# A change to a kernel

A Trainium2 kernel in raw Bass. Each change is traced through the code before it is run; then its result is given, and at the end why.

## The inputs

From the reference program:

~~~python
D_MODEL = 1024
BATCH = 1
SEQ = 2048
DEPTH = 1
N_META = 16
HEAD_DIM = 64
N_Q_HEADS = 8
N_KV_HEADS = 2
GROUP = N_Q_HEADS // N_KV_HEADS
ATTN_W = N_Q_HEADS * HEAD_DIM
KV_W = N_KV_HEADS * HEAD_DIM
CONV_W = D_MODEL - ATTN_W
IN_W = ATTN_W + 2 * KV_W + 2 * CONV_W
WINDOW = 128
BLOCK = 128
CONV_K = 31
CONV_PAD = CONV_K // 2
N_EXPERTS = 32
TOP_K = 4
D_FF = D_MODEL
SWIGLU_LIMIT = 7.0
SWIGLU_ALPHA = 1.702
RMS_EPS = 1e-6
LN_EPS = 1e-5
NEG_INF = -1e30
kernel_name = 'hymba_conformer_swa_moe_encoder_layer'
_drawn_inputs = setup_inputs
def setup_inputs(seed: int = 0) -> dict:
    key = jax.random.key(seed)
    ks = jax.random.split(key, 20)
    f = jnp.float32
    nrm = lambda k, s, sc: jax.random.normal(k, s, f) * sc
    return {
        'x': nrm(ks[0], (BATCH, SEQ, D_MODEL), 1.0),
        'meta_tokens': nrm(ks[1], (N_META, D_MODEL), 1.0),
        'norm1_g': 1.0 + nrm(ks[2], (DEPTH, D_MODEL), 0.02),
        'w_in': nrm(ks[3], (DEPTH, D_MODEL, IN_W), D_MODEL ** -0.5),
        'q_norm_g': 1.0 + nrm(ks[4], (DEPTH, HEAD_DIM), 0.02),
        'k_norm_g': 1.0 + nrm(ks[5], (DEPTH, HEAD_DIM), 0.02),
        'attn_sink': nrm(ks[6], (DEPTH, N_Q_HEADS), 0.5),
        'dw_w': nrm(ks[7], (DEPTH, CONV_K, 1, CONV_W), CONV_K ** -0.5),
        'dw_b': nrm(ks[8], (DEPTH, CONV_W), 0.02),
        'conv_ln_g': 1.0 + nrm(ks[9], (DEPTH, CONV_W), 0.02),
        'conv_ln_b': nrm(ks[10], (DEPTH, CONV_W), 0.02),
        'w_out': nrm(ks[11], (DEPTH, D_MODEL, D_MODEL), D_MODEL ** -0.5),
        'norm2_g': 1.0 + nrm(ks[12], (DEPTH, D_MODEL), 0.02),
        'router_w': nrm(ks[13], (DEPTH, D_MODEL, N_EXPERTS), D_MODEL ** -0.5),
        'router_b': nrm(ks[14], (DEPTH, N_EXPERTS), 0.01),
        'w_gate_up': nrm(ks[15], (DEPTH, N_EXPERTS, D_MODEL, 2 * D_FF), D_MODEL ** -0.5),
        'b_gate_up': nrm(ks[16], (DEPTH, N_EXPERTS, 2 * D_FF), 0.02),
        'w_down': nrm(ks[17], (DEPTH, N_EXPERTS, D_FF, D_MODEL), D_FF ** -0.5),
        'b_down': nrm(ks[18], (DEPTH, N_EXPERTS, D_MODEL), 0.02),
    }
def setup_inputs(seed=0):
    import zlib
    import numpy as np
    out = dict(_drawn_inputs(seed))
    spreads = {}
    factors = {'q_norm_g': 3.853,
     'k_norm_g': 4.099,
     'attn_sink': 137.625,
     'b_gate_up': 5.484,
     'b_down': 6.321}
    for name, (base, spread) in spreads.items():
        noise = np.random.default_rng([zlib.crc32(name.encode()), seed]).standard_normal(out[name].shape)
        drawn = base * np.exp(spread * noise) if base else spread * noise
        out[name] = __import__('jax').numpy.asarray(drawn.astype(out[name].dtype))
    for name, factor in factors.items():
        out[name] = (out[name] * factor).astype(out[name].dtype)
    return out
~~~

## The kernel

This version passes the check below. Parts that the changes do not touch are left out, as marked.

~~~python
from contextlib import ExitStack
import concourse.bass as bass
from concourse import mybir
F32 = mybir.dt.float32
F32R = mybir.dt.float32r
I32 = mybir.dt.int32
U32 = mybir.dt.uint32
ALU = mybir.AluOpType
ACT = mybir.ActivationFunctionType
AX_X = mybir.AxisListType.X
ds = bass.ds
P = 128
D = 1024
KD = D // P
SEQ = 2048
META = 16
L = META + SEQ
TILES = SEQ // P
HEAD = 64
N_Q = 8
N_KV = 2
GROUP = N_Q // N_KV
ATTN = N_Q * HEAD
KV = N_KV * HEAD
QK = ATTN + KV
CONV = D - ATTN
CC = CONV // P
IN_W = ATTN + 2 * KV + 2 * CONV
TAPS = 31
PAD = 16
BAND = 3 * P
KEYS = META + BAND
EXPERTS = 32
TOP = 4
FF = D
PASS = 384
REGION = -(-SEQ // PASS) * PASS
SLOTS = EXPERTS * REGION
ROWS = SEQ * TOP
PT = PASS // P
WIDTHS = list(range(192, PASS + 1, 32))
MAX_PASSES = (SEQ * TOP + EXPERTS * (PASS - 1)) // PASS
TABLE = 64
RMS_EPS = 1e-6
LN_EPS = 1e-5
NEG = -1e30
LIMIT = 7.0
ALPHA = 1.702
# ... lines 49 to 54 left out
    def __init__(self, eng, sem):
        self.eng, self.sem, self.base, self.n = eng, sem, 0, 0
    def begin(self, base):
        self.base, self.n = base, 0
# ... lines 59 to 80 left out
def build(nc, a, out, stop=None):
    k = Kernel()
    k.nc, k.a, k.out = nc, a, out
    k.hn = nc.dram_tensor("hn_rows", [SEQ, D], F32, kind="Internal").ap()
    k.h2 = nc.dram_tensor("h2_rows", [SEQ, D], F32, kind="Internal").ap()
    k.slot_list = nc.dram_tensor("slot_list", [SLOTS, 2], I32, kind="Internal").ap()
    k.y = [nc.dram_tensor(f"expert_rows{s}", [ROWS, D // 2], F32, kind="Internal").ap() for s in range(2)]
    k.table = nc.dram_tensor("pass_table", [TABLE, 4], I32, kind="Internal").ap()
    with ExitStack() as whole:
        k.ident = whole.enter_context(nc.sbuf_tensor("ident", [P, P], F32))
        k.eps = whole.enter_context(nc.sbuf_tensor("eps", [P, 2], F32))
        k.gates = whole.enter_context(nc.sbuf_tensor("gates", [P, TILES, TOP], F32))
        k.count = whole.enter_context(nc.sbuf_tensor("count", [P, EXPERTS], F32))
        k.tab = whole.enter_context(nc.sbuf_tensor("tab", [1, TABLE * 4], I32))
        with ExitStack() as front:
            def keep(name, shape, dt=F32):
                return front.enter_context(nc.sbuf_tensor(name, shape, dt))
            k.qT = keep("qT", [P, GROUP, SEQ])
            k.conv = keep("conv", [P, CC, L])
            with ExitStack() as mixer:
                def keep2(name, shape, dt=F32):
                    return mixer.enter_context(nc.sbuf_tensor(name, shape, dt))
# ... lines 103 to 121 left out
def project(k):
    nc, a = k.nc, k.a
    PAIR = 2 * P
    ITERS = 1 + SEQ // PAIR
    with ExitStack() as ctx:
        def sb(name, shape, dt=F32):
            return ctx.enter_context(nc.sbuf_tensor("project_" + name, shape, dt))
        def sem(name):
            return ctx.enter_context(nc.semaphore("project_" + name))
# ... lines 131 to 148 left out
        tp = ctx.enter_context(nc.psum_tensor("project_tp", [P, 2, 512], F32))
        q_ps = ctx.enter_context(nc.psum_tensor("project_q_ps", [P, ATTN], F32))
        kv_ps = ctx.enter_context(nc.psum_tensor("project_kv_ps", [P, 512], F32))
        u_ps = ctx.enter_context(nc.psum_tensor("project_u_ps", [P, CC, 2, PAIR], F32))
# ... lines 153 to 180 left out
        def rows(n, s):
            return a["meta_tokens"] if isinstance(n, int) and n == 0 else x[ds((n - 1) * PAIR + s * P, P), :]
        with nc.Block() as block:
            @block.sync
            def _(sp):
                def load(n, s, w):
                    wait(sp, xn_turned, 2 * (n - 1) + s + 1)
                    sp.dma_start(x_rows[s][0:w, :], rows(n, s)).then_inc(x_loaded[s], 16)
                for s in range(2):
                    load(0, s, META)
                for kk in range(KD):
                    sp.dma_start(w_in[:, kk, :], w_view[:, kk, :]).then_inc(w_loaded, 16)
                with sp.Fori(1, ITERS) as n:
                    for s in range(2):
                        load(n, s, P)
            @block.gpsimd
            def _(pool):
                pool.memset(k.eps[:, 0:1], RMS_EPS).then_inc(eps_ready, 1)
                pool.memset(k.eps[:, 1:2], LN_EPS).then_inc(eps_ready, 1)
                pool.memset(k.ident[:, :], 0.0).then_inc(ident_zeroed, 1)
                pool.wait_ge(ident_zeroed, 1)
                pool.affine_select(out=k.ident[:, :], in_=k.ident[:, :], compare_op=ALU.not_equal,
                                   fill=1.0, base=0, pattern=[[-1, P]], channel_multiplier=1) \
                    .then_inc(ident_ready, 1)
                pool.memset(hc[:, :, 0:PAD], 0.0).then_inc(pads_ready, 1)
                pool.memset(hc[:, :, PAD + L:], 0.0).then_inc(pads_ready, 1)
                pool.memset(k.kT[:, :], 0.0).then_inc(pads_ready, 1)
                pool.memset(k.v[:, :, :], 0.0).then_inc(pads_ready, 1)
# ... lines 209 to 406 left out
def attend(k):
    nc, a = k.nc, k.a
    with ExitStack() as ctx:
        def sb(name, shape, dt=F32):
            return ctx.enter_context(nc.sbuf_tensor("attend_" + name, shape, dt))
        def sem(name):
            return ctx.enter_context(nc.semaphore("attend_" + name))
# ... lines 414 to 431 left out
        s_ps = ctx.enter_context(nc.psum_tensor("attend_s_ps", [P, GROUP, 512], F32))
        pt_ps = ctx.enter_context(nc.psum_tensor("attend_pt_ps", [P, 2, 512], F32))
        o_ps = ctx.enter_context(nc.psum_tensor("attend_o_ps", [P, ATTN], F32))
        ot_ps = ctx.enter_context(nc.psum_tensor("attend_ot_ps", [P, ATTN], F32))
# ... lines 436 to 454 left out
        BLOCKS = TILES
        with nc.Block() as block:
            @block.sync
            def _(sp):
                sp.wait_ge(empty_made, 2)
                sp.dma_start(k.slot_list.rearrange("(p n) two -> p (n two)", p=P),
                             empty[:, :, :].rearrange("p n two -> p (n two)")).then_inc(empty_stored, 16)
                sp.wait_ge(empty_stored, 16)
            @block.gpsimd
            def _(pool):
                pool.memset(empty[:, :, 0:1], 0).then_inc(empty_made, 1)
                pool.memset(empty[:, :, 1:2], ROWS).then_inc(empty_made, 1)
                pool.memset(dist_i[:, 0:META], 0).then_inc(dist_made, 1)
                pool.iota(dist_i[:, META:], pattern=[[1, BAND]], base=-P, channel_multiplier=-1) \
                    .then_inc(dist_made, 1)
                def stage(b):
                    wait(pool, scores_ready, 2 * b)
                    pool.tensor_copy(q_block[:, :, :], k.qT[:, :, ds(b * P, P)]).then_inc(q_staged, 1)
                    pool.tensor_copy(k_band[:, :], k.kT[:, ds(b * P + META, BAND)]).then_inc(q_staged, 1)
                stage(0)
                with pool.Fori(1, BLOCKS) as b:
                    stage(b)
# ... lines 477 to 534 left out
            def _(act):
                act.dma_start(sink[:, :], a["attn_sink"][0:1, :].to_broadcast([P, N_Q])).then_inc(sink_loaded, 16)
                def exps(g, u):
                    act.wait_ge(top_ready, 2 * u + 2)
                    wait(act, probs_turned, GROUP * (u - 1))
                    for i in range(GROUP):
                        nc.scalar.activation(probs[g][:, i, :], scores[g][:, i, :], ACT.Exp,
                                             bias=neg_top[g][:, i:i + 1],
                                             accum_out=total[g][:, i:i + 1]).then_inc(probs_ready, 1)
                    nc.scalar.activation(sink_exp[g][:, :], sink_gap[g][:, :], ACT.Exp).then_inc(exp_done, 1)
                def copies(u):
                    for i in range(0, GROUP, 2):
                        h = u * GROUP + i
                        act.wait_ge(probs_turned, h + 1)
                        wait(act, pT_used, h - 1)
                        nc.scalar.activation(pT[0][:, 0:BAND], pt_ps[:, 0, 0:BAND], ACT.Copy)
                        nc.scalar.activation(pT[0][0:META, BAND:512], pt_ps[0:META, 0, BAND:512], ACT.Copy) \
                          .then_inc(pT_ready[0], 1)
                def store(b):
                    act.wait_ge(o_turned, b + 1)
                    nc.scalar.activation(k.qT[:, :, ds(b * P, P)], ot_ps[:, :].rearrange("p (i t) -> p i t", t=P),
                                         ACT.Copy).then_inc(o_stored, 1)
                act.sem_inc(o_stored, 1)
                exps(0, 0)
                exps(1, 1)
                copies(0)
                with act.Fori(1, BLOCKS) as b:
                    exps(0, 2 * b)
                    copies(2 * b - 1)
                    exps(1, 2 * b + 1)
                    copies(2 * b)
                    store(b - 1)
                copies(2 * BLOCKS - 1)
                store(BLOCKS - 1)
            @block.vector
            def _(dve):
# ... lines 571 to 627 left out
                FIRST, CHAIN = 6, 8
# ... lines 629 to 636 left out
def conv_norm(k):
    nc, a = k.nc, k.a
    SPAN = 512
    with ExitStack() as ctx:
        def sb(name, shape, dt=F32):
            return ctx.enter_context(nc.sbuf_tensor("conv_norm_" + name, shape, dt))
        def sem(name):
            return ctx.enter_context(nc.semaphore("conv_norm_" + name))
# ... lines 645 to 650 left out
        mean_ps = ctx.enter_context(nc.psum_tensor("conv_norm_mean_ps", [P, 2, SPAN], F32))
        var_ps = ctx.enter_context(nc.psum_tensor("conv_norm_var_ps", [P, 2, SPAN], F32))
# ... lines 653 to 663 left out
        def z(i, c=None):
            at = ds(META + i * SPAN, SPAN)
            return k.conv[:, :, at] if c is None else k.conv[:, c, at]
# ... lines 667 to 669 left out
            def _(pool):
                pool.memset(ones[:, :], 1.0 / CONV).then_inc(ones_ready, 1)
            @block.tensor
            def _(pe):
                pe.wait_ge(ones_ready, 1)
                def mean(i, par, m):
                    for c in range(CC):
                        mm = nc.tensor.matmul(mean_ps[:, par, :], ones[:, :], z(i, c), start=c == 0, stop=c == CC - 1)
                    mm.then_inc(mean_ready, 1)
                def variance(i, par, m):
                    pe.wait_ge(squared, i + 1)
                    for c in range(CC):
                        mm = nc.tensor.matmul(var_ps[:, par, :], ones[:, :], side[par][:, c, :],
                                              start=c == 0, stop=c == CC - 1)
                    mm.then_inc(var_ready, 1)
                for i in range(spans):
                    if i < 2:
                        mean(i, i % 2, i // 2)
                for i in range(spans):
                    variance(i, i % 2, i // 2)
                    if i + 2 < spans:
                        pe.wait_ge(centred, i + 1)
                        mean(i + 2, i % 2, i // 2)
            @block.scalar
            def _(act):
                act.dma_start(gain[:, :], a["conv_ln_g"]).then_inc(small_loaded, 16)
                act.dma_start(shift[:, :], a["conv_ln_b"]).then_inc(small_loaded, 16)
                act.wait_ge(small_loaded, 32)
                def square(i):
                    act.wait_ge(centred, i + 1)
                    wait(act, swished, i - 1)
                    nc.scalar.activation(side[i % 2][:, :, :], z(i), ACT.Square).then_inc(squared, 1)
                def sigmoid(i):
                    act.wait_ge(scaled, i + 1)
                    for c in range(CC):
                        nc.scalar.activation(side[i % 2][:, c, :], z(i, c), ACT.Sigmoid, scale=gain[:, c:c + 1],
                                             bias=shift[:, c:c + 1]).then_inc(sigmoid_ready, 1)
                def deviation(i):
                    act.wait_ge(var_ready, i + 1)
                    wait(act, scaled, i - 1)
                    nc.scalar.activation(root[i % 2][:, :], var_ps[:, i % 2, :], ACT.Sqrt, bias=k.eps[:, 1:2]) \
                      .then_inc(root_ready, 1)
                square(0)
                for i in range(spans):
                    if i + 1 < spans:
                        square(i + 1)
                    deviation(i)
                    sigmoid(i)
            @block.vector
            def _(dve):
                chain = Chain(dve, vec_chain)
                dve.wait_ge(small_loaded, 32)
                def centre(i):
                    dve.wait_ge(mean_ready, i + 1)
                    nc.vector.tensor_tensor(z(i), z(i), mean_ps[:, i % 2, :].unsqueeze(1).to_broadcast([P, CC, SPAN]),
                                            ALU.subtract).then_inc(centred, 1)
                def scale(i):
                    dve.wait_ge(root_ready, i + 1)
                    chain.after(nc.vector.reciprocal(inv[i % 2][:, :], root[i % 2][:, :]))
                    nc.vector.tensor_tensor(z(i), z(i), inv[i % 2][:, :].unsqueeze(1).to_broadcast([P, CC, SPAN]),
                                            ALU.mult).then_inc(scaled, 1)
                def swish(i):
                    dve.wait_ge(sigmoid_ready, CC * (i + 1))
                    for c in range(CC):
                        ins = nc.vector.tensor_scalar(z(i, c), z(i, c), gain[:, c:c + 1], shift[:, c:c + 1],
                                                      ALU.mult, ALU.add)
                    chain.after(ins)
                    nc.vector.tensor_tensor(z(i), z(i), side[i % 2][:, :, :], ALU.mult).then_inc(swished, 1)
                centre(0)
                for i in range(spans):
                    if i + 1 < spans:
                        centre(i + 1)
                    scale(i)
                    swish(i)
def route(k):
    nc, a = k.nc, k.a
    with ExitStack() as ctx:
        def sb(name, shape, dt=F32):
            return ctx.enter_context(nc.sbuf_tensor("route_" + name, shape, dt))
        def two(name, shape, dt=F32):
            return [sb(f"{name}{s}", shape, dt) for s in range(2)]
        def sem(name):
            return ctx.enter_context(nc.semaphore("route_" + name))
        def sem2(name):
            return [sem(f"{name}{s}") for s in range(2)]
# ... lines 755 to 759 left out
        before = sb("before", [P, P])
# ... lines 761 to 797 left out
        op_ps = ctx.enter_context(nc.psum_tensor("route_op_ps", [P, D], F32))
        tp_ps = ctx.enter_context(nc.psum_tensor("route_tp_ps", [P, KD, P], F32))
        gb_ps = ctx.enter_context(nc.psum_tensor("route_gb_ps", [P, D], F32))
        lg_ps = ctx.enter_context(nc.psum_tensor("route_lg_ps", [P, 512], F32))
        rk_ps = ctx.enter_context(nc.psum_tensor("route_rk_ps", [P, 512], F32))
# ... lines 803 to 836 left out
        with nc.Block() as block:
            @block.sync
            def _(sp):
                for g in range(N_KV):
                    sp.dma_start(w_out[g * HEAD:(g + 1) * HEAD, 0:GROUP, :], w_attn[g]).then_inc(w_loaded, 16)
                sp.dma_start(w_out[:, GROUP:, :], w_conv).then_inc(w_loaded, 16)
                def load(t, par, m):
                    wait(sp, h2_ready, t - 1)
                    sp.dma_start(x_t[par][:, :], x[ds(t * P, P), :]).then_inc(x_loaded[par], 16)
                def store_hn(t, par, m):
                    sp.wait_ge(hn_ready, t + 1)
                    sp.dma_start(k.hn[ds(t * P, P), :], hn[par][:, :]).then_inc(hn_stored[par], 16)
                def store_h2(t, par, m):
                    sp.wait_ge(h2b_ready, t + 1)
                    sp.dma_start(k.h2[ds(t * P, P), :], h2b[par][:, :]).then_inc(h2b_stored[par], 16)
                def nothing(t, par, m):
                    pass
                pipeline(sp, TILES, [load, store_hn, nothing, store_h2])
                for s in range(2):
                    sp.wait_ge(hn_stored[s], 16 * (TILES // 2))
                    sp.wait_ge(h2b_stored[s], 16 * (TILES // 2))
            @block.gpsimd
            def _(pool):
                pool.memset(ones[:, :], 1.0).then_inc(made, 1)
                pool.iota(col_i[:, :], pattern=[[1, EXPERTS]], base=0, channel_multiplier=0).then_inc(made, 1)
                pool.iota(token_i[:, :], pattern=[[0, 1]], base=0, channel_multiplier=1).then_inc(made, 1)
                pool.iota(choice_i[:, :], pattern=[[1, TOP]], base=0, channel_multiplier=0).then_inc(made, 1)
                pool.wait_ge(made, 4)
                pool.affine_select(out=before[:, :], in_=ones[:, :], compare_op=ALU.is_gt, fill=0.0, base=0,
                                   pattern=[[1, P]], channel_multiplier=-1).then_inc(made_masks, 1)
                def stage(t, par, m):
                    wait(pool, proj_ready, t - 1)
                    pool.tensor_copy(mixed[par][:, 0:GROUP, :], k.qT[:, :, ds(t * P, P)]).then_inc(staged, 1)
                    pool.tensor_copy(mixed[par][:, GROUP:, :], k.conv[:, :, ds(t * P + META, P)]).then_inc(staged, 1)
                def nothing(t, par, m):
                    pass
                def scatter(t, par, m):
                    pool.wait_ge(placed, t + 1)
                    pool.sem_inc(scatter_begun, 1)
                    for j in range(TOP):
                        pool.indirect_dma_start(
                            k.slot_list, bass.IndirectOffsetOnAxis(ap=place_i[par][:, j:j + 1], axis=0),
                            tile_entry[par][:, j, :], None).then_inc(scattered[par], 16)
                pipeline(pool, TILES, [stage, nothing, scatter])
                for s in range(2):
                    pool.wait_ge(scattered[s], 16 * TOP * (TILES // 2))
            @block.scalar
            def _(act):
                act.dma_start(rw[:, :, :], a["router_w"][0].rearrange("(k p) e -> p k e", p=P)).then_inc(small_loaded, 16)
                act.dma_start(rb[:, :], a["router_b"][0:1, :].to_broadcast([P, EXPERTS])).then_inc(small_loaded, 16)
                act.dma_start(g2[:, :], a["norm2_g"][0:1, :].to_broadcast([P, D])).then_inc(small_loaded, 16)
                act.dma_start(b_down[:, :], a["b_down"][0]).then_inc(small_loaded, 16)
                def square(t, par, m):
                    act.wait_ge(h2_ready, t + 1)
                    wait(act, ss_ready, t)
                    nc.scalar.activation(squares[:, :], h2[par][:, :], ACT.Square, accum_out=ss[par][:, :]) \
                      .then_inc(ss_ready, 1)
                    act.wait_ge(ss_ready, t + 1)
                    nc.scalar.activation(root[par][:, :], ss[par][:, :], ACT.Sqrt, scale=1.0 / D,
                                         bias=k.eps[:, 0:1]).then_inc(root_ready, 1)
                def router(t, par, m):
                    act.wait_ge(hn_turned, t + 1)
                    wait(act, router_ready, t)
                    nc.scalar.activation(hnT[:, :, :], tp_ps[:, :, :], ACT.Copy).then_inc(hnT_ready, 1)
                    act.wait_ge(best_ready, t + 1)
                    nc.scalar.activation(powers[par][:, :], best[par][:, 0:TOP], ACT.Exp, bias=neg_best[:, 0:1],
                                         accum_out=power_sum[par][:, :]).then_inc(powers_ready, 1)
                def gate_up(t, par, m):
                    act.wait_ge(rank_ready, t + 1)
                    wait(act, bias_ready, t)
                    nc.scalar.activation(gateT[:, :], lg_ps[0:EXPERTS, P:2 * P], ACT.Copy).then_inc(gateT_ready, 1)
                pipeline(act, TILES, [square, router, gate_up])
# ... lines 909 to 951 left out
            def _(dve):
                setup = Chain(dve, vec_setup)
                norm, choose, put = Chain(dve, chain0), Chain(dve, chain1), Chain(dve, chain2)
                CHOOSE, PUT = 7, 6
# ... lines 956 to 1027 left out
def plan(k):
    nc = k.nc
    with ExitStack() as ctx:
        def sb(name, shape, dt=F32):
            return ctx.enter_context(nc.sbuf_tensor("plan_" + name, shape, dt))
        def sem(name):
            return ctx.enter_context(nc.semaphore("plan_" + name))
        T = TABLE
# ... lines 1036 to 1056 left out
            def _(pool):
                pool.iota(row_i[:, :], pattern=[[0, 1]], base=0, channel_multiplier=1).then_inc(rows_made, 1)
                pool.memset(ones[:, :], 1.0).then_inc(rows_made, 1)
                pool.iota(col_i[:, :], pattern=[[1, EXPERTS]], base=0, channel_multiplier=0).then_inc(rows_made, 1)
            @block.vector
            def _(dve):
                chain = Chain(dve, vec_chain)
                count = k.count[0:T, :]
                dve.wait_ge(rows_made, 3)
                chain.after(nc.vector.tensor_copy(row[:, :], row_i[:, :]))
                chain.after(nc.vector.tensor_copy(col[:, :], col_i[:, :]))
                chain.after(nc.vector.tensor_scalar(passes[:, :], count, 0.0, None, ALU.is_gt))
                for j in range(1, -(-REGION // PASS)):
                    chain.after(nc.vector.scalar_tensor_tensor(out=passes[:, :], in0=count, scalar=float(j * PASS),
                                                               in1=passes[:, :], op0=ALU.is_gt, op1=ALU.add))
                chain.after(nc.vector.tensor_tensor_scan(upto[:, :], ones[:, :], passes[:, :], 0.0,
                                                         ALU.mult, ALU.add))
                chain.after(nc.vector.tensor_scalar(past[:, :], upto[:, :], row[:, 0:1], None, ALU.is_le))
                chain.after(nc.vector.tensor_reduce(expert[:, :], past[:, :], AX_X, ALU.add))
                chain.after(nc.vector.tensor_tensor(past_passes[:, :], past[:, :], passes[:, :], ALU.mult))
                chain.after(nc.vector.tensor_reduce(used[:, :], past_passes[:, :], AX_X, ALU.add))
                chain.after(nc.vector.tensor_scalar(entry[:, 0:1], expert[:, :], float(EXPERTS - 1), None, ALU.min))
                chain.after(nc.vector.tensor_tensor(chunk[:, :], row[:, :], used[:, :], ALU.subtract))
                chain.after(nc.vector.tensor_scalar(chunk[:, :], chunk[:, :], float(PASS), None, ALU.mult))
                chain.after(nc.vector.scalar_tensor_tensor(out=entry[:, 1:2], in0=entry[:, 0:1],
                                                           scalar=float(REGION), in1=chunk[:, :],
                                                           op0=ALU.mult, op1=ALU.add))
                chain.after(nc.vector.tensor_scalar(entry[:, 1:2], entry[:, 1:2], float(SLOTS - PASS), None, ALU.min))
                chain.after(nc.vector.tensor_copy(entry[:, 2:3], upto[:, EXPERTS - 1:EXPERTS]))
                chain.after(nc.vector.tensor_scalar(past[:, :], col[:, :], entry[:, 0:1], None, ALU.is_equal))
                chain.after(nc.vector.tensor_tensor(past[:, :], past[:, :], count, ALU.mult))
                chain.after(nc.vector.tensor_reduce(expert[:, :], past[:, :], AX_X, ALU.add))
                chain.after(nc.vector.tensor_tensor(entry[:, 3:4], expert[:, :], chunk[:, :], ALU.subtract))
                chain.after(nc.vector.tensor_scalar(entry[:, 3:4], entry[:, 3:4], 0.0, None, ALU.max))
                nc.vector.tensor_copy(entry_i[:, :], entry[:, :]).then_inc(table_ready, 1)
            @block.sync
            def _(sp):
                sp.wait_ge(table_ready, 1)
                sp.dma_start(k.table, entry_i[:, :]).then_inc(table_stored, 16)
                sp.wait_ge(table_stored, 16)
                sp.dma_start(k.tab[:, :], k.table.rearrange("r c -> (r c)").rearrange("(one n) -> one n", one=1)) \
                  .then_inc(table_loaded, 16)
                sp.wait_ge(table_loaded, 16)
def pass_count(k, eng):
    return eng.value_load(k.tab[0:1, 2:3], min_val=1, max_val=MAX_PASSES)
def pass_expert(k, eng, p):
    return eng.value_load(k.tab[0:1, ds(p * 4, 1)], min_val=0, max_val=EXPERTS - 1)
def pass_rows(k, eng, p):
    return eng.value_load(k.tab[0:1, ds(p * 4 + 3, 1)], min_val=0, max_val=SEQ)
def pass_slot(k, eng, p):
    return eng.value_load(k.tab[0:1, ds(p * 4 + 1, 1)], min_val=0, max_val=SLOTS - PASS)
def experts(k):
    nc, a = k.nc, k.a
    CHUNKS = 6
    BUFFERS = 3
    LEAD = 2
    HALF = 512
    F = FF // P
    with ExitStack() as ctx:
        def sb(name, shape, dt=F32):
            return ctx.enter_context(nc.sbuf_tensor("experts_" + name, shape, dt))
        def two(name, shape, dt=F32):
            return [sb(f"{name}{s}", shape, dt) for s in range(2)]
        def sem(name):
            return ctx.enter_context(nc.semaphore("experts_" + name))
        def sem2(name):
            return [sem(f"{name}{s}") for s in range(2)]
        raw = [sb(f"raw{s}", [P, KD // 2, HALF]) for s in range(3)]
        wh = [sb(f"wh{s}", [P, KD, HALF], F32R) for s in range(3)]
        wl = [sb(f"wl{s}", [P, KD, HALF], F32R) for s in range(3)]
        xs = sb("xs", [P, PT, D])
        xh = sb("xh", [P, KD, PASS], F32R)
        xl = sb("xl", [P, KD, PASS], F32R)
        ah = sb("ah", [P, F, PASS], F32R)
        al = sb("al", [P, F, PASS], F32R)
        index = sb("index", [P, PT, 2], I32)
        to_row = sb("to_row", [P, PT], I32)
        g_act = two("g_act", [P, PASS])
        u_act = two("u_act", [P, PASS])
        sg = two("sg", [P, PASS])
        gs = two("gs", [P, PASS])
        act_f = two("act_f", [P, PASS])
        y_rows = two("y_rows", [P, HALF])
        bias_rows = sb("bias_rows", [EXPERTS, 2 * FF // 4])
        bias_gu = sb("bias_gu", [P, 2 * F, EXPERTS])
        gu_ps = ctx.enter_context(nc.psum_tensor("experts_gu_ps", [P, 2, 2, 512], F32))
        dn_ps = ctx.enter_context(nc.psum_tensor("experts_dn_ps", [P, 2, 512], F32))
        xt_ps = ctx.enter_context(nc.psum_tensor("experts_xt_ps", [P, 2, 512], F32))
        bias_loaded = sem("bias_loaded")
        bias_turned = sem("bias_turned")
        bias_copied = sem("bias_copied")
        w_loaded = [sem(f"w_loaded{s}") for s in range(3)]
        high_ready = sem("high_ready")
        low_ready = sem("low_ready")
        index_loaded = sem("index_loaded")
        gather_begun = sem("gather_begun")
        gathered = sem("gathered")
        rows_kept = sem("rows_kept")
        x_turned = sem("x_turned")
        xh_ready = sem("xh_ready")
        xl_ready = sem("xl_ready")
        banks_cleared = sem("banks_cleared")
        gu_ready = sem("gu_ready")
        g_ready = sem("g_ready")
        gu_taken = sem("gu_taken")
        sg_ready = sem("sg_ready")
        gs_ready = sem("gs_ready")
        act_ready = sem("act_ready")
        ah_ready = sem("ah_ready")
        al_ready = sem("al_ready")
        dn_ready = sem("dn_ready")
        y_ready = sem("y_ready")
        y_stored = sem2("y_stored")
        y_free = sem("y_free")
        w_gu = a["w_gate_up"][0].rearrange("e (k p) f -> e p k f", p=P)
        w_dn = a["w_down"][0].rearrange("e (k p) f -> e p k f", p=P)
        with nc.Block() as block:
            @block.sync
            def _(sp):
                BQ = 2 * FF // 4
                for q in range(4):
                    wait(sp, bias_turned, q)
                    sp.dma_start(bias_rows[:, :], a["b_gate_up"][0, :, q * BQ:(q + 1) * BQ]) \
                      .then_inc(bias_loaded, 16)
                def load(e, c, part, j):
                    sp.wait_ge(low_ready, j + 1)
                    to = (2 * c + part) % 3
                    ks = slice(part * 4, part * 4 + 4)
                    if c < 4:
                        for side in range(2):
                            first = side * FF + c * 256
                            sp.dma_start(raw[to][:, :, side * 256:(side + 1) * 256],
                                         w_gu[ds(e, 1), :, ks, first:first + 256]
                                         .rearrange("one p k f -> p (one k) f")).then_inc(w_loaded[to], 16)
                    else:
                        for side in range(2):
                            k0 = part * 4 + side * 2
                            sp.dma_start(raw[to][:, side * 2:side * 2 + 2, :],
                                         w_dn[ds(e, 1), :, k0:k0 + 2, (c - 4) * HALF:(c - 3) * HALF]
                                         .rearrange("one p k f -> p (one k) f")).then_inc(w_loaded[to], 16)
                total = pass_count(k, sp)
                first = pass_expert(k, sp, 0)
                for c in range(LEAD):
                    for part in range(2):
                        load(first, c, part, 2 * c + part)
                with sp.Fori(0, total) as p:
                    e = pass_expert(k, sp, p)
                    for c in range(LEAD, CHUNKS):
                        for part in range(2):
                            load(e, c, part, p * (2 * CHUNKS) + (2 * c + part))
                    e_next = pass_expert(k, sp, p + 1)
                    for c in range(LEAD):
                        for part in range(2):
                            load(e_next, c, part, p * (2 * CHUNKS) + (2 * (CHUNKS + c) + part))
            @block.gpsimd
            def _(pool):
                def gather(p, n):
                    slot = pass_slot(k, pool, p)
                    pool.dma_start(index[:, :, :], k.slot_list[ds(slot, PASS), :].rearrange("(t p) two -> p t two", p=P)) \
                        .then_inc(index_loaded, 16)
                    pool.wait_ge(index_loaded, 16 * n)
                    pool.sem_inc(gather_begun, 1)
                    for t in range(PT):
                        pool.indirect_dma_start(xs[:, t, :], None, k.hn,
                                                bass.IndirectOffsetOnAxis(ap=index[:, t, 0:1], axis=0)) \
                            .then_inc(gathered, 16)
                def keep_rows(n):
                    pool.sem_inc(gather_begun, 1)
                    pool.tensor_copy(to_row[:, :], index[:, :, 1]).then_inc(rows_kept, 1)
                    pool.wait_ge(rows_kept, n)
                    pool.sem_inc(gather_begun, 1)
                total = pass_count(k, pool)
                gather(0, 1)
                pool.wait_ge(x_turned, 2 * PT)
                keep_rows(1)
                gather(1, 2)
                with pool.Fori(0, total) as p:
                    for f in range(F):
                        pool.wait_ge(sg_ready, p * F + (f + 1))
                        pool.tensor_tensor(gs[f % 2][:, :], g_act[f % 2][:, :], sg[f % 2][:, :], ALU.mult).then_inc(gs_ready, 1)
                    for q in range(2 * PT):
                        half, t = q // PT, q % PT
                        pool.wait_ge(y_ready, p * (2 * PT) + (q + 3))
                        pool.sem_inc(gather_begun, 1)
                        pool.indirect_dma_start(k.y[half], bass.IndirectOffsetOnAxis(ap=to_row[:, t:t + 1], axis=0),
                                                y_rows[q % 2][:, :], None, bounds_check=ROWS - 1, oob_is_err=False) \
                            .then_inc(y_stored[q % 2], 16)
                        pool.wait_ge(y_stored[q % 2], (p * PT + (q // 2 + 1)) * 16)
                        pool.sem_inc(y_free, 1)
                    pool.wait_ge(x_turned, p * (2 * PT) + 4 * PT)
                    keep_rows(p + 2)
                    gather(p + 2, p + 3)
                pool.wait_ge(gathered, (total + 2) * (16 * PT))
            @block.scalar
            def _(act):
                def high(p, c, part):
                    if c >= BUFFERS:
                        act.wait_ge(gu_ready, p * F + 2 * (c - BUFFERS + 1))
                    elif not isinstance(p, int) and c == 0:
                        act.wait_ge(gu_ready, (p - 1) * F + F)
                    elif not isinstance(p, int) and c == 1:
                        act.wait_ge(dn_ready, (p - 1) * (2 * PT) + PT)
                    of = (2 * c + part) % 3
                    act.wait_ge(w_loaded[of], (p * (2 * CHUNKS // 3) + ((2 * c + part) // 3 + 1)) * 32)
                    nc.scalar.activation(wh[c % 3][:, part * 4:part * 4 + 4, :], raw[of][:, :, :], ACT.Copy) \
                      .then_inc(high_ready, 1)
                def x_high(p, q):
                    act.wait_ge(x_turned, p * (2 * PT) + (q + 1))
                    k0, t = q % 2 * 4, q // 2
                    nc.scalar.activation(xh[:, k0:k0 + 4, t * P:(t + 1) * P],
                                         xt_ps[:, q % 2, :].rearrange("p (k t) -> p k t", t=P), ACT.Copy) \
                      .then_inc(xh_ready, 1)
                act.sem_inc(y_ready, 2)
                act.sem_inc(y_free, 2)
                total = pass_count(k, act)
                for c in range(LEAD):
                    for part in range(2):
                        high(0, c, part)
                for q in range(2 * PT):
                    x_high(0, q)
                with act.Fori(0, total) as p:
                    def act_high(f):
                        act.wait_ge(act_ready, p * F + (f + 1))
                        nc.scalar.activation(ah[:, f, :], act_f[f % 2][:, :], ACT.Copy).then_inc(ah_ready, 1)
                    for f in range(F):
                        act.wait_ge(g_ready, p * F + (f + 1))
                        nc.scalar.activation(sg[f % 2][:, :], g_act[f % 2][:, :], ACT.Sigmoid, scale=ALPHA) \
                          .then_inc(sg_ready, 1)
                        if f >= 1:
                            act_high(f - 1)
                        if f < F - 2:
                            high(p, LEAD + f // 2, f % 2)
                    act_high(F - 1)
                    high(p, CHUNKS - 1, 0)
                    x_high(p + 1, 0)
                    for q in range(2 * PT):
                        if q + 1 < 2 * PT:
                            x_high(p + 1, q + 1)
                        act.wait_ge(dn_ready, p * (2 * PT) + (q + 1))
                        act.wait_ge(y_free, p * (2 * PT) + (q + 1))
                        nc.scalar.activation(y_rows[q % 2][:, :], dn_ps[:, q % 2, :], ACT.Copy).then_inc(y_ready, 1)
                        if q == 0:
                            high(p, CHUNKS - 1, 1)
                        elif q <= 2 * LEAD:
                            high(p + 1, (q - 1) // 2, (q - 1) % 2)
            @block.tensor
            def _(pe):
                total = pass_count(k, pe)
                for q in range(4):
                    pe.wait_ge(bias_loaded, 16 * (q + 1))
                    wait(pe, bias_copied, q)
                    for i in range(4):
                        mm = nc.tensor.transpose(xt_ps[:, 0, i * EXPERTS:(i + 1) * EXPERTS],
                                                 bias_rows[:, i * P:(i + 1) * P], k.ident[0:EXPERTS, 0:EXPERTS])
                    mm.then_inc(bias_turned, 1)
                pe.wait_ge(bias_copied, 4)
                def turn(p, q):
                    k0, t = q % 2 * 4, q // 2
                    pe.wait_ge(gathered, (p + 1) * (16 * PT))
                    pe.wait_ge(xl_ready, p * (2 * PT) + (q + 1))
                    for i in range(4):
                        mm = nc.tensor.transpose(xt_ps[:, q % 2, i * P:(i + 1) * P],
                                                 xs[:, t, (k0 + i) * P:(k0 + i + 1) * P], k.ident[:, :])
                    mm.then_inc(x_turned, 1)
                for q in range(2 * PT):
                    turn(0, q)
                def gate_up(p, width):
                    for c in range(4):
                        h, lo = wh[c % 3], wl[c % 3]
                        pe.wait_ge(low_ready, p * (2 * CHUNKS) + (2 * c + 2 + 3))
                        for f2 in range(2):
                            f = 2 * c + f2
                            pe.wait_ge(gu_taken, p * F + (f + 1))
                            for part in range(2):
                                at = slice(part * 256 + f2 * P, part * 256 + (f2 + 1) * P)
                                o = gu_ps[:, f2, part, 0:width]
                                for kk in range(KD):
                                    nc.tensor.matmul(o, h[:, kk, at], xh[:, kk, 0:width], start=kk == 0, stop=False)
                                    nc.tensor.matmul(o, h[:, kk, at], xl[:, kk, 0:width], start=False, stop=False)
                                    mm = nc.tensor.matmul(o, lo[:, kk, at], xh[:, kk, 0:width], start=False,
                                                          stop=kk == KD - 1)
                            mm.then_inc(gu_ready, 1)
                def by_width(p, rows, widths):
                    if len(widths) == 1:
                        gate_up(p, widths[0])
                        return
                    mid = len(widths) // 2
                    with pe.If(rows > widths[mid - 1]):
                        by_width(p, rows, widths[mid:])
                    with pe.Else():
                        by_width(p, rows, widths[:mid])
                def down(p, q, wait_rows):
                    half, t = q // PT, q % PT
                    h, lo = wh[(4 + half) % 3], wl[(4 + half) % 3]
                    o = dn_ps[:, q % 2, :]
                    for f in range(F):
                        if wait_rows:
                            pe.wait_ge(al_ready, p * F + (f + 1))
                        at = slice(t * P, (t + 1) * P)
                        nc.tensor.matmul(o, ah[:, f, at], h[:, f, :], start=f == 0, stop=False)
                        nc.tensor.matmul(o, ah[:, f, at], lo[:, f, :], start=False, stop=False)
                        mm = nc.tensor.matmul(o, al[:, f, at], h[:, f, :], start=False, stop=f == F - 1)
                    mm.then_inc(dn_ready, 1)
                pe.wait_ge(banks_cleared, 2)
                with pe.Fori(0, total) as p:
                    rows = pass_rows(k, pe, p)
                    pe.wait_ge(xl_ready, p * (2 * PT) + (2 * PT + 2))
                    by_width(p, rows, WIDTHS)
                    turn(p + 1, 0)
                    for q in range(2 * PT):
                        half, t = q // PT, q % PT
                        if q + 1 < 2 * PT:
                            turn(p + 1, q + 1)
                        if t == 0:
                            pe.wait_ge(low_ready, p * (2 * CHUNKS) + (2 * (4 + half) + 2 + 3))
                        pe.wait_ge(y_ready, p * (2 * PT) + (q + 1))
                        if t == 0:
                            down(p, q, q == 0)
                        else:
                            with pe.If(rows > t * P):
                                down(p, q, False)
                            with pe.Else():
                                pe.wait_ge(dn_ready, p * (2 * PT) + q)
                                pe.sem_inc(dn_ready, 1)
            @block.vector
            def _(dve):
                def low(p, c, part):
                    dve.wait_ge(high_ready, p * (2 * CHUNKS) + (2 * c + part + 1))
                    ks = slice(part * 4, part * 4 + 4)
                    nc.vector.tensor_tensor(wl[c % 3][:, ks, :], raw[(2 * c + part) % 3][:, :, :],
                                            wh[c % 3][:, ks, :].bitcast(F32), ALU.subtract) \
                      .then_inc(low_ready, 1)
                def x_low(p, q):
                    dve.wait_ge(xh_ready, p * (2 * PT) + (q + 1))
                    k0, t = q % 2 * 4, q // 2
                    at = slice(t * P, (t + 1) * P)
                    nc.vector.tensor_tensor(xl[:, k0:k0 + 4, at],
                                            xt_ps[:, q % 2, :].rearrange("p (k t) -> p k t", t=P),
                                            xh[:, k0:k0 + 4, at].bitcast(F32), ALU.subtract).then_inc(xl_ready, 1)
                dve.sem_inc(low_ready, 3)
                dve.sem_inc(xl_ready, 2)
                dve.sem_inc(gu_taken, 2)
                total = pass_count(k, dve)
                for q in range(4):
                    dve.wait_ge(bias_turned, q + 1)
                    nc.vector.tensor_scalar(bias_gu[:, 4 * q:4 * q + 4, :],
                                            xt_ps[:, 0, 0:4 * EXPERTS].rearrange("p (c e) -> p c e", e=EXPERTS),
                                            1.0 if q >= 2 else 0.0, None, ALU.add).then_inc(bias_copied, 1)
                dve.wait_ge(bias_copied, 4)
                nc.vector.memset(gu_ps[:, :, :, :], 0.0).then_inc(banks_cleared, 1)
                nc.vector.memset(dn_ps[:, :, :], 0.0).then_inc(banks_cleared, 1)
                for c in range(LEAD):
                    for part in range(2):
                        low(0, c, part)
                for q in range(2 * PT):
                    x_low(0, q)
                with dve.Fori(0, total) as p:
                    e = pass_expert(k, dve, p)
                    def take(f):
                        dve.wait_ge(gu_ready, p * F + (f + 1))
                        nc.vector.tensor_scalar(g_act[f % 2][:, :], gu_ps[:, f % 2, 0, 0:PASS],
                                                bias_gu[:, f, ds(e, 1)], LIMIT, ALU.add, ALU.min) \
                          .then_inc(g_ready, 1)
                        nc.vector.tensor_scalar(u_act[f % 2][:, :], gu_ps[:, f % 2, 1, 0:PASS],
                                                bias_gu[:, F + f, ds(e, 1)], LIMIT + 1.0, ALU.add, ALU.min) \
                          .then_inc(gu_taken, 1)
                    def act_mul(f):
                        dve.wait_ge(gu_taken, p * F + (f + 3))
                        dve.wait_ge(gs_ready, p * F + (f + 1))
                        nc.vector.scalar_tensor_tensor(out=act_f[f % 2][:, :], in0=u_act[f % 2][:, :],
                                                       scalar=1.0 - LIMIT, in1=gs[f % 2][:, :],
                                                       op0=ALU.max, op1=ALU.mult).then_inc(act_ready, 1)
                    def act_low(f):
                        dve.wait_ge(ah_ready, p * F + (f + 1))
                        nc.vector.tensor_tensor(al[:, f, :], act_f[f % 2][:, :], ah[:, f, :].bitcast(F32),
                                                ALU.subtract).then_inc(al_ready, 1)
                    for f in range(F):
                        take(f)
                        if f >= 1:
                            act_mul(f - 1)
                            act_low(f - 1)
                        if f < F - 2:
                            low(p, LEAD + f // 2, f % 2)
                    act_mul(F - 1)
                    act_low(F - 1)
                    low(p, CHUNKS - 1, 0)
                    x_low(p + 1, 0)
                    for q in range(2 * PT):
                        if q + 1 < 2 * PT:
                            x_low(p + 1, q + 1)
                        if q == 0:
                            low(p, CHUNKS - 1, 1)
                        elif q <= 2 * LEAD:
                            low(p + 1, (q - 1) // 2, (q - 1) % 2)
def combine(k):
    nc = k.nc
    out = k.out[0]
    with ExitStack() as ctx:
        def two(name, shape, dt=F32):
            return [ctx.enter_context(nc.sbuf_tensor(f"combine_{name}{s}", shape, dt)) for s in range(2)]
        def sem(name):
            return ctx.enter_context(nc.semaphore("combine_" + name))
        def sem2(name):
            return [sem(f"{name}{s}") for s in range(2)]
        HALF = D // 2
        h2 = two("h2", [P, D])
        rows = two("rows", [P, 2, TOP, HALF])
        h2_loaded = sem2("h2_loaded")
        rows_loaded = sem2("rows_loaded")
        summed = sem("summed")
        out_stored = sem2("out_stored")
        vec_chain = sem("vec_chain")
        def nothing(t, par, m):
            pass
        with nc.Block() as block:
            @block.sync
            def _(sp):
                def load(t, par, m):
                    wait(sp, summed, 2 * (t - 1))
                    for half in range(2):
                        sp.dma_start(rows[par][:, half, :, :].rearrange("p j c -> p (j c)"),
                                     k.y[half][ds(t * (P * TOP), P * TOP), :].rearrange("(p j) c -> p (j c)", j=TOP)) \
                          .then_inc(rows_loaded[par], 16)
                pipeline(sp, TILES, [load, nothing])
            @block.scalar
            def _(act):
                def load(t, par, m):
                    wait(act, out_stored[par], 16 * m)
                    act.dma_start(h2[par][:, :], k.h2[ds(t * P, P), :]).then_inc(h2_loaded[par], 16)
                def store(t, par, m):
                    act.wait_ge(summed, 2 * t + 2)
                    act.dma_start(out[ds(t * P, P), :], h2[par][:, :]).then_inc(out_stored[par], 16)
                pipeline(act, TILES, [load, store])
                for s in range(2):
                    act.wait_ge(out_stored[s], 16 * (TILES // 2))
            @block.vector
            def _(dve):
                chain = Chain(dve, vec_chain)
                def add(t, par, m):
                    chain.begin(t * (TOP - 1))
                    dve.wait_ge(h2_loaded[par], 16 * (m + 1))
                    dve.wait_ge(rows_loaded[par], 32 * (m + 1))
                    for j in range(TOP):
                        for half in range(2):
                            cols = slice(half * HALF, (half + 1) * HALF)
                            ins = nc.vector.scalar_tensor_tensor(
                                out=h2[par][:, cols], in0=rows[par][:, half, j, :],
                                scalar=k.gates[:, ds(t, 1), j:j + 1].rearrange("p one j -> p (one j)"),
                                in1=h2[par][:, cols], op0=ALU.mult, op1=ALU.add)
                            if j == TOP - 1:
                                ins.then_inc(summed, 1)
                        if j < TOP - 1:
                            chain.after(ins)
                pipeline(dve, TILES, [add, nothing])
NAMES = ["x", "meta_tokens", "norm1_g", "w_in", "q_norm_g", "k_norm_g", "attn_sink", "dw_w", "dw_b", "conv_ln_g",
         "conv_ln_b", "w_out", "norm2_g", "router_w", "router_b", "w_gate_up", "b_gate_up", "w_down", "b_down"]
def lay_out(inputs):
    import numpy as np
    arrays = {name: np.asarray(inputs[name]) for name in NAMES}
    for name in ("norm1_g", "dw_b", "conv_ln_g", "conv_ln_b"):
        arrays[name] = arrays[name][0].reshape(-1, P).T
    for name in ("q_norm_g", "k_norm_g"):
        arrays[name] = arrays[name][0].reshape(HEAD, 1)
    arrays["dw_w"] = arrays["dw_w"][0, :, 0, :].T
    return {"in_" + name: np.ascontiguousarray(v) for name, v in arrays.items()}
def kernel(**inputs):
    import concourse.bacc as bacc
    from concourse.bass_utils import run_bass_kernel_spmd
    nc = bacc.Bacc("TRN2", target_bir_lowering=False, num_devices=1)
    arrays = lay_out(inputs)
    aps = {name[3:]: nc.dram_tensor(name, a.shape, mybir.dt.from_np(a.dtype), kind="ExternalInput").ap()
           for name, a in arrays.items()}
    out = nc.dram_tensor("out", (1, SEQ, D), F32, kind="ExternalOutput").ap()
    build(nc, aps, out)
    result = run_bass_kernel_spmd(nc, [arrays], core_ids=[0])
    return result.results[0]["out"]
~~~

## The check

Each version is built for the chip and then run in the instruction-level simulator with its race detector on. The run must end, and the outputs must be finite and agree with the reference within bounds. A version can fail by a data race, a semaphore race, a deadlock, NaN or inf, wrong values, a read of memory that it has not written, or a refusal by the build. The simulator fills memory that was never written with NaN and refuses most reads of bytes that still belong to an earlier tile.

## Change 1, to the kernel above

~~~diff
--- before.py
+++ after.py
@@ -1284,21 +1284,20 @@
                           .then_inc(sg_ready, 1)
                         if f >= 1:
                             act_high(f - 1)
-                        if f < F - 2:
+                        if f < F - 1:
                             high(p, LEAD + f // 2, f % 2)
                     act_high(F - 1)
-                    high(p, CHUNKS - 1, 0)
                     x_high(p + 1, 0)
+                    x_high(p + 1, 1)
+                    high(p, CHUNKS - 1, 1)
                     for q in range(2 * PT):
-                        if q + 1 < 2 * PT:
-                            x_high(p + 1, q + 1)
                         act.wait_ge(dn_ready, p * (2 * PT) + (q + 1))
                         act.wait_ge(y_free, p * (2 * PT) + (q + 1))
                         nc.scalar.activation(y_rows[q % 2][:, :], dn_ps[:, q % 2, :], ACT.Copy).then_inc(y_ready, 1)
-                        if q == 0:
-                            high(p, CHUNKS - 1, 1)
-                        elif q <= 2 * LEAD:
-                            high(p + 1, (q - 1) // 2, (q - 1) % 2)
+                        if q + 2 < 2 * PT:
+                            x_high(p + 1, q + 2)
+                        if q < 2 * LEAD:
+                            high(p + 1, q // 2, q % 2)
             @block.tensor
             def _(pe):
                 total = pass_count(k, pe)
@@ -1434,20 +1433,19 @@
                         take(f)
                         if f >= 1:
                             act_mul(f - 1)
+                            low(p, LEAD + (f - 1) // 2, (f - 1) % 2)
                             act_low(f - 1)
-                        if f < F - 2:
-                            low(p, LEAD + f // 2, f % 2)
                     act_mul(F - 1)
                     act_low(F - 1)
+                    x_low(p + 1, 0)
+                    x_low(p + 1, 1)
                     low(p, CHUNKS - 1, 0)
-                    x_low(p + 1, 0)
+                    low(p, CHUNKS - 1, 1)
                     for q in range(2 * PT):
-                        if q + 1 < 2 * PT:
-                            x_low(p + 1, q + 1)
-                        if q == 0:
-                            low(p, CHUNKS - 1, 1)
-                        elif q <= 2 * LEAD:
-                            low(p + 1, (q - 1) // 2, (q - 1) % 2)
+                        if q + 2 < 2 * PT:
+                            x_low(p + 1, q + 2)
+                        if q < 2 * LEAD:
+                            low(p + 1, q // 2, q % 2)
 def combine(k):
     nc = k.nc
     out = k.out[0]
~~~

### Trace

1. Hunks.
 - Scalar queue, `f` loop: the guard goes from `f < F - 2` to `f < F - 1`, and `high(p, CHUNKS - 1, 0)` after the loop is removed. This touches `wh`, `raw`, `w_loaded` and `high_ready`.
 - Scalar tail: `x_high(p + 1, 0)`, `x_high(p + 1, 1)` and `high(p, CHUNKS - 1, 1)` come before the `q` loop. Inside it, `x_high(p + 1, q + 2)` and `high(p + 1, q // 2, q % 2)` follow the `y_rows` copy.
 - Vector `f` loop: `low(p, LEAD + (f - 1) // 2, (f - 1) % 2)` sits under `if f >= 1`, and the old `if f < F - 2` call goes. This touches `wl`, `raw` and `low_ready`.
 - Vector tail: `x_low` 0 and 1, then `low(p, CHUNKS - 1, 0)` (a kept context line), then `low(p, CHUNKS - 1, 1)`. The `q` loop is reshaped like the scalar one.

2. Scalar count of `high`, with F = 8 and LEAD = 2. f = 0..6 gives (2,0), (2,1), (3,0), (3,1), (4,0), (4,1), (5,0). Then come (5,1) and, at q = 0..3, (0,0), (0,1), (1,0), (1,1) of the next pass. The total is 12 per pass, which matches `p * (2 * CHUNKS)`.

3. Are the `wh` overwrites still guarded? (5,0) at f = 6 waits `gu_ready >= p*8 + 6`, so the c = 2 matmuls have finished with `wh[2]`. Next-pass (0,·) waits `gu_ready` 8(p+1), after c = 3 has used `wh[0]`. Next-pass (1,0), now at q = 2, waits `dn_ready >= 6p + 3`, so the three half-0 `down` calls have finished with `wh[1]`. These close.

4. Does the scalar queue stall at the new place of (5,0)? It is piece 10, and `load` j = 10 waits `low_ready >= 11`. With `dve.sem_inc(low_ready, 3)` that means lows 0..7 are done. Low 7 is (3,1), issued on the vector queue at f = 4, and needs only high (3,1) from scalar f = 3. `act_low(6)` on vector needs `act_high(6)` from scalar f = 7, whose `g_ready` 8 comes from `take(7)`, earlier in the same vector trip. No cycle here.

5. Early transposes: `x_high(p + 1, 1)` needs `x_turned >= 6(p+1) + 2`. The tensor queue runs `turn(p + 1, 0)` after `by_width` and `turn(p + 1, 1)` at q = 0 before `down`. The latter needs `xl_ready >= 6(p+1) + 2`, already met by the initial 2 plus the six `x_low` of this pass. `x_high(p + 1, 2)` at q = 0 follows the `dn_ready` 6p + 1 wait. `turn(p + 1, 2)` comes on the tensor queue after `down(0)` and needs `x_low(p + 1, 0)`, already issued. `xh` is written only after gate-up ended. No deadlock and no new conflict on `xt_ps` shows.

6. Vector count of `low`. The call now runs for f = 1..7, seven times:
 - f = 1: (2,0)
 - f = 2: (2,1)
 - f = 3: (3,0)
 - f = 4: (3,1)
 - f = 5: (4,0)
 - f = 6: (4,1)
 - f = 7: LEAD + 6 // 2 = 5 and 6 % 2 = 0, so (5,0)

 After the loop `low(p, CHUNKS - 1, 0)` is (5,0) again, then (5,1), then four of the next pass. That is 7 + 2 + 4 = 13 per pass, against 12 in every `low_ready` wait. Is the second (5,0) harmless, being the same subtraction over the same bytes? That depends on who may write `raw[1]` in between.

7. Pass 0 in numbers. The prologue gives `low_ready` = 3 + 4 = 7. Lows f = 1..7 bring it to 14 when the first (5,0), piece 10 in `raw[10 % 3]` = `raw[1]`, completes. On the sync queue, j = 12 waits 13 and writes `raw[0]`. Then `load(e_next, 0, 1, 13)` has `sp.wait_ge(low_ready, 14)` and `to = (2*0 + 1) % 3 = 1`, so it writes `raw[1]`. The wait is met by the first (5,0). The second (5,0) still has to read `raw[(2 * c + part) % 3]` = `raw[1]`.

8. Does anything hold load 13 behind the second reading, or that reading before the load? Between the two readings the vector queue runs `act_low(6)`, `act_mul(7)`, `act_low(7)`, `x_low(p + 1, 0)` and `x_low(p + 1, 1)`. In `load` the sync queue waits on nothing but `low_ready`. The second reading waits only for `high_ready >= 11`, set before its first run. It takes no wait on `w_loaded`. So the DMA's write into `raw[1]` and the vector read of `raw[1]` are unordered. This happens in pass 0 with `total >= 1`, since the loads for `e_next` are issued unconditionally.

9. Consequence for values: the five instructions in between include waits on the tensor engine for two transposes, so the next expert's weights may well have landed. The repeat would then write `wl[2]`, k 0..3, as new raw minus old `wh`, a large wrong residue that `down` for half 1 consumes.

10. The surplus increment also opens later gates. The second (5,0) brings `low_ready` to 15. Load 14, `sp.wait_ge(low_ready, 15)`, writes `raw[2]` although (5,1), piece 11 in `raw[2]`, has not been read by `low` and perhaps not by `high`. `down` at q = 3 waits `2 * 5 + 2 + 3` = 15 and may read `wl[2][:, 4:8]` before (5,1) writes it. From pass 1 on, every `low_ready` wait is one more increment short.

11. Semaphore view: `low_ready` has one incrementing queue after the start, so its waits are not ambiguous by themselves. Load 14 could raise `w_loaded[2]` around the scalar wait for piece 11, but that gate opens only after load 13's gate. The unordered `raw[1]` access is met first.

12. Weighing: steps 2 to 5 leave the scalar and tensor sides consistent, and no cycle appears. The extra increment loosens waits and cannot block them. The certain fault is the doubled `low(p, CHUNKS - 1, 0)`, whose second read of `raw[1]` is unordered with load 13 on every schedule. Wrong residues come after it. The forecast is that the race detector reports a data race on `raw` in pass 0 of `experts`.

Verdict before the run: it fails with a data race (chance of passing: 2 in 100).

### Result

The version failed with a data race.

~~~text
RaceCondition: Single-core race (core 0)
READ(experts_raw1) without proper synchronization with prior op WRITE(experts_raw1) that updates experts_w_loaded1 to 144, but this READ only waited on experts_w_loaded1 >= 128. The prior op is SDMA packets on HWDGE queue of SP (qSPDynamicHW) engines 0,1,2,3,4,5,6,7,8,9,10,11,12,13,14,15 (#110 on engine 0).
Prior Instruction I-4530 :  SP DMACopy out=[dt.float32@experts_raw1_set:[[2048, 128], [512, 4], [1, 256]], R64[SP_bcreg0_lo:SP_bcreg0_hi]] in=[dt.float32@in_w_gate_up_set:R[SP_tmp_4528][[2048, 128], [262144, 4], [1, 256]], R64[SP_bcreg0_lo:SP_bcreg0_hi]] queue=qSPDynamicHW mode=Copy oob_is_err=True cce_op=AluOpType.bypass single_packet=False ant_dge_precooked=True  update:S[experts_w_loaded1]+=16
Current Instruction I-8657 : DVE TensorTensor wait:S[experts_high_ready]>=R[DVE_tmp_8631] out=[dt.float32r@experts_wl2_set:[[4096, 128], [1, 2048]]] in=[dt.float32@experts_raw1_set:[[2048, 128], [1, 2048]], dt.float32@experts_wh2_set:[[4096, 128], [1, 2048]]] op=AluOpType.subtract  update:S[experts_low_ready]++1
~~~

## Trying a fix

Steps 6 to 8 found it. Pieces 1, 4, 7 and 10 bring `w_loaded[1]` to 128; the first DMA of load 13 makes 144. The reading DVE subtract is the second `low(p, CHUNKS - 1, 0)`. A repair that leaves one run of piece 10 restores twelve increments.

~~~diff
--- before.py
+++ after.py
@@ -1440,5 +1440,4 @@
                     x_low(p + 1, 0)
                     x_low(p + 1, 1)
-                    low(p, CHUNKS - 1, 0)
                     low(p, CHUNKS - 1, 1)
                     for q in range(2 * PT):
~~~

Seven lows in the `f` loop, (5,1) and four of the next pass make twelve. Load 13 at `low_ready` 14 then follows the only `low` of piece 10, and half 1 of `down` at 15 follows (5,1). The remaining risk is a wait cycle in the reordered tails: each load needs a low three pieces back, each `turn` an `x_low` two back, and both are issued earlier. No cycle shows, so a pass is likely. Chance of passing: 94 in 100.

The patched version passed the check.

The run confirms that the doubled `low(p, CHUNKS - 1, 0)` set off the race and that the reordered tails end with right values in the simulator; the patched version was not run on a chip. The patch cures the fault. It adds no wait and keeps every other move of the change, (5,0) at f = 7 included. Stopping the loop call at (4,1) and keeping the tail call would also give twelve.

## Why change 1 failed

The deciding rule is in the code: `low_ready` counts releases of `raw`, so each `low` must be the last reader of its buffer, with exactly 12 per pass. Before the change the guard `if f < F - 2:` ended the loop at (3,1) + 2 pieces, that is at (4,1), and the tail did (5,0) once.

A chip would be harmed. The Trainium skill's architecture page calls unsynchronised concurrent access to the same memory a real hazard, and the second subtraction could combine new weights with the old `wh[2]`. The wrong values were not run.

The trace in hindsight. Steps 6 to 8 decided it, and they hold. The result settles the question at the end of step 6, who may write `raw[1]` between the two reads.

The early release of `raw[2]` in step 10 comes from the same extra increment. The patched version does not have it, since its count is 12. Step 10 is wrong that `down` at q = 3 may read `wl[2][:, 4:8]` before (5,1) writes it. The `low_ready` wait alone would allow that, but `turn(p + 1, 4)` stands before that `down` on the tensor queue and waits `xl_ready >= 6(p+1) + 5`. That needs `x_low(p + 1, 2)`, which the vector queue runs after `low(p, CHUNKS - 1, 1)`. The wrong residue of step 9 was not run. The patched version also bears out steps 2 to 5, as far as the simulator goes. No step rested on left-out lines.

To carry over. When calls that release a buffer by a counting semaphore are moved between a loop and its tail, list the pieces for every trip including the last, and compare the total per pass with the stride in the waits; a piece done twice releases its buffer before its second read.
